# A change to a kernel

A Trainium2 kernel in raw Bass. Each change is traced through the code before it is run; then its result is given, and at the end why.

## The inputs

From the reference program:

~~~python
D_MODEL = 1024
BATCH = 1
SEQ = 512
DEPTH = 1
HEAD_DIM = 64
SWA_Q_HEADS = 8
SWA_KV_HEADS = 2
SWA_WINDOW = 128
FOX_HEADS = 8
BLOCK = 128
ROPE_THETA = 10000.0
N_EXPERTS = 32
TOP_K = 4
D_FF_EXPERT = D_MODEL
SWIGLU_LIMIT = 7.0
SWIGLU_ALPHA = 1.702
EPS = 1e-6
NEG = -1e30
ATTN_SCALE = HEAD_DIM ** -0.5
SWA_Q_W = SWA_Q_HEADS * HEAD_DIM
SWA_KV_W = SWA_KV_HEADS * HEAD_DIM
FOX_W = FOX_HEADS * HEAD_DIM
IN_SPLITS = (SWA_Q_W, SWA_KV_W, SWA_KV_W, FOX_W, FOX_W, FOX_W, FOX_HEADS, 2 * D_MODEL)
IN_W = SWA_Q_W + 2 * SWA_KV_W + 3 * FOX_W + FOX_HEADS + 2 * D_MODEL
kernel_name = "hybrid_swa_sink_fox_moe_block"
_drawn_inputs = setup_inputs
def setup_inputs(seed: int = 0) -> dict:
    key = jax.random.key(seed)
    ks = jax.random.split(key, 24)
    f32 = jnp.float32
    def nrm(k, shape, scale):
        return jax.random.normal(k, shape, f32) * scale
    L = DEPTH
    return {
        "x": nrm(ks[0], (BATCH, SEQ, D_MODEL), 1.0),
        "positions": (jnp.arange(SEQ, dtype=jnp.int32)[None, :]
                      + jax.random.randint(ks[1], (BATCH, 1), 0, 4096, dtype=jnp.int32)),
        "norm1_g": 1.0 + nrm(ks[2], (L, D_MODEL), 0.02),
        "w_in": nrm(ks[3], (L, D_MODEL, IN_W), D_MODEL ** -0.5),
        "b_forget": 3.0 + nrm(ks[4], (L, FOX_HEADS), 0.5),
        "b_gate": nrm(ks[5], (L, 2 * D_MODEL), 0.02),
        "q_norm_swa": 1.0 + nrm(ks[6], (L, HEAD_DIM), 0.02),
        "k_norm_swa": 1.0 + nrm(ks[7], (L, HEAD_DIM), 0.02),
        "sinks": nrm(ks[8], (L, SWA_Q_HEADS), 0.5),
        "q_norm_fox": 1.0 + nrm(ks[9], (L, HEAD_DIM), 0.02),
        "k_norm_fox": 1.0 + nrm(ks[10], (L, HEAD_DIM), 0.02),
        "w_o_swa": nrm(ks[11], (L, SWA_Q_W, D_MODEL), SWA_Q_W ** -0.5),
        "w_o_fox": nrm(ks[12], (L, FOX_W, D_MODEL), FOX_W ** -0.5),
        "w_out": nrm(ks[13], (L, D_MODEL, D_MODEL), D_MODEL ** -0.5),
        "norm2_g": 1.0 + nrm(ks[14], (L, D_MODEL), 0.02),
        "w_router": nrm(ks[15], (L, D_MODEL, N_EXPERTS), D_MODEL ** -0.5),
        "b_router": nrm(ks[16], (L, N_EXPERTS), 0.01),
        "w_gate_up": nrm(ks[17], (L, N_EXPERTS, D_MODEL, 2 * D_FF_EXPERT), D_MODEL ** -0.5),
        "b_gate_up": nrm(ks[18], (L, N_EXPERTS, 2 * D_FF_EXPERT), 0.01),
        "w_down": nrm(ks[19], (L, N_EXPERTS, D_FF_EXPERT, D_MODEL), D_FF_EXPERT ** -0.5),
        "b_down": nrm(ks[20], (L, N_EXPERTS, D_MODEL), 0.01),
    }
def setup_inputs(seed=0):
    import zlib
    import numpy as np
    out = dict(_drawn_inputs(seed))
    spreads = {}
    factors = {'b_gate': 4.408,
     'q_norm_swa': 3.457,
     'k_norm_swa': 3.969,
     'sinks': 31.057,
     'k_norm_fox': 3.563,
     'b_gate_up': 8.0,
     'b_down': 8.0}
    for name, (base, spread) in spreads.items():
        noise = np.random.default_rng([zlib.crc32(name.encode()), seed]).standard_normal(out[name].shape)
        drawn = base * np.exp(spread * noise) if base else spread * noise
        out[name] = __import__('jax').numpy.asarray(drawn.astype(out[name].dtype))
    for name, factor in factors.items():
        out[name] = (out[name] * factor).astype(out[name].dtype)
    return out
~~~

## The kernel

This version passes the check below. Parts that the changes do not touch are left out, as marked.

~~~python
from contextlib import ExitStack
import numpy as np
import concourse.bass as bass
from concourse import mybir
F32 = mybir.dt.float32
F32R = mybir.dt.float32r
BF16 = mybir.dt.bfloat16
I32 = mybir.dt.int32
ALU = mybir.AluOpType
ACT = mybir.ActivationFunctionType
AX = mybir.AxisListType
P = 128
HD = 64
ROPE_THETA = 10000.0
TOP_K = 4
LIMIT = 7.0
ALPHA = 1.702
EPS = 1e-6
NEG = -1e30
SCALE = HD ** -0.5
GW = 256
GROUP = 32
N_GROUPS = 3
SLOTS = GROUP * N_GROUPS
MAGIC = 12582912.0
TWO_PI = 2.0 * np.pi
# ... lines 27 to 29 left out
def bc(ap, axis, n):
    new = ap.unsqueeze(axis)
    shape = list(new.shape)
    shape[axis] = n
    return new.broadcast_to(shape)
def hybrid_block(nc, x, positions, norm1_g, w_in, b_forget, b_gate, q_norm_swa, k_norm_swa, sinks,
                 q_norm_fox, k_norm_fox, w_o_swa, w_o_fox, w_out, norm2_g, w_router, b_router,
                 w_gate_up, b_gate_up, w_down, b_down, out):
    T, D = x.shape[1:]
    NB, KD = T // P, D // P
    HF = b_forget.shape[1]
    HQ = sinks.shape[1]
    QW, FW = HQ * HD, HF * HD
    KV = (w_in.shape[2] - QW - 3 * FW - HF - 2 * D) // (2 * HD)
    KVW = KV * HD
    QKV = QW + 2 * KVW + 3 * FW
    E, F = w_gate_up.shape[1], w_down.shape[2]
    F2 = 2 * F
    assert (NB, KD, HQ, HF, KV, E, F, QKV) == (4, 8, 8, 8, 2, 32, 1024, 2304)
    KA, VA, QF = QW, QW + KVW, QW + 2 * KVW
    KF, VF = QF + FW, QF + 2 * FW
    FL, GATE = QKV, QKV + HF
    SWA_H, FOX_H = HQ + KV, 2 * HF
    N_QKV, N_GATE, N_O, N_OUT = QKV // GW, 2 * D // GW, D // GW, D // GW
    N_WIDE = N_QKV // 2
    QKV_OUT = N_WIDE + N_QKV % 2
    KH = KD // 2
    G_GATE, G_O = N_QKV, N_QKV + N_GATE
    G_OUT = G_O + N_O
    G_END = G_OUT + N_OUT
    SMALL, N_SMALL = 2 * GROUP, E // 2
    MAX_EXTRA = T * TOP_K // SMALL - 1
    LEVELS = -(-T // SMALL) - 1
    ITEMS = 2 * E + 2
    PAIRS = E // 2 - 1
    MAX_PAIRS = PAIRS + -(-MAX_EXTRA // 2)
# ... lines 66 to 70 left out
    with ExitStack() as ctx:
# ... lines 72 to 75 left out
            def __init__(self, size):
                self.start, self.end = Region.top, Region.top + size
                self.at = self.start
                Region.top = self.end
                assert self.end <= nc.sbuf_usable_end, (self.end, nc.sbuf_usable_end)
            def rewind(self, offset=0):
                self.at = self.start + offset
            def put(self, name, shape, dt=F32):
                size = int(np.prod(shape[1:])) * (2 if dt == BF16 else 4)
                t = nc.alloc_sbuf_tensor_at(name, shape, dt, offset=self.at)
                Region.offset[name] = self.at
                self.at += (size + 31) // 32 * 32
                assert self.at <= self.end, (name, self.at - self.end)
                return t
        def in_place_of(old, name, shape, dt=F32):
            return nc.alloc_sbuf_tensor_at(name, shape, dt, offset=Region.offset[old])
        K = 1024
# ... lines 93 to 121 left out
        x_tok = xreg.put("x_tok", [P, NB, D])
# ... lines 123 to 140 left out
        xg = r2.put("xg", [SLOTS, D])
        xT = r2.put("xT", [P, KD, SLOTS])
# ... lines 143 to 164 left out
        HN = SWA_H + FOX_H
        ident = const.put("ident", [P, P])
# ... lines 167 to 190 left out
        g2_near = const.put("g2_near", [P, KD])
# ... lines 192 to 226 left out
        put_even, put_even_b = in_place_of("upto", "put_even", [P, T], F32R), in_place_of("c_rows", "put_even_b", [P, T], F32R)
        put_odd = in_place_of("w_rt", "put_odd", [P, T], F32R)
# ... lines 229 to 275 left out
        gu_tok = r1.put("gu_tok", [P, N_GROUPS, F // 2])
        act_g = r1.put("act_g", [P, KD, SLOTS])
        act_u = r1.put("act_u", [P, KD, SLOTS])
        act_s = r1.put("act_s", [P, KD, SLOTS])
        gate_all = r1.put("gate_all", [P, ITEMS, 2])
        ps = ctx.enter_context(nc.psum_tensor("ps", [P, 8, 512], F32))
        xT_a = ps[:, 6, 0:5 * SLOTS].rearrange("p (k s) -> p k s", k=5)
        xT_b = ps[:, 7, 0:3 * SLOTS].rearrange("p (k s) -> p k s", k=3)
        list_v = ps[:, 3, 0:10].rearrange("p (a n) -> p a n", a=2)
        cnt_col, order_row, big_ps = ps[0:E, 4, 64:65], ps[0:1, 0, 0:E], ps[:, 0, E:2 * E]
        extra_ps = ps[:, 3, 128:128 + 3 * E].rearrange("p (a x) -> p a x", a=3)
        h2_dram = nc.dram_tensor("h2_dram", (T, D), F32, kind="Internal").ap()
        x_v = x[0].rearrange("(c p) d -> p c d", p=P)
        w_in_v = w_in[0].rearrange("(k p) n -> p k n", p=P)
        w_oa_v = w_o_swa[0].rearrange("(k p) n -> p k n", p=P)
# ... lines 291 to 294 left out
        def sem(name):
            return ctx.enter_context(nc.semaphore(name))
# ... lines 297 to 323 left out
        h2_ready, h2_stored = sem("h2_ready"), sem("h2_stored")
# ... lines 325 to 334 left out
        row_sum, gates_step = sem("row_sum"), sem("gates_step")
        sel_ready, list_ps, idx_ready, xg_in = sem("sel_ready"), sem("list_ps"), sem("idx_ready"), sem("xg_in")
        xT_ps, xT_ready = sem("xT_ps"), sem("xT_ready")
        gu_used = [sem(f"gu_used{q}") for q in range(KD // 2)]
        bank_done, rows_kept, gu_turned, gu_out = sem("bank_done"), sem("rows_kept"), sem("gu_turned"), sem("gu_out")
        g_ready, u_ready, sig_ready, gs_ready = sem("g_ready"), sem("u_ready"), sem("sig_ready"), sem("gs_ready")
        a_ready = sem("a_ready")
        dn_used = [sem(f"dn_used{j}") for j in (0, 1)]
        y_high, y_kept, put_ready = sem("y_high"), sem("y_kept"), sem("put_ready")
        sums_ps, sums_added, out_done = sem("sums_ps"), sem("sums_added"), sem("out_done")
        row_copied, turn = sem("row_copied"), sem("turn")
        x_raw, token_ready = sem("x_raw"), sem("token_ready")
        def groups(i):
            return N_GROUPS - i % 2
        def groups_before(i):
            return 3 * i - i // 2
        def lists_before(i):
            return 2 * i - i // 2
        def counted(per_pair, at, pair):
            return at if pair is None else pair * per_pair + at
        def gu_chunk(k):
            return gu_head[:, k, :] if k < 6 else gu_tail[:, k - 6, :]
        def dn_chunk(i, j):
            return (dn_odd0, dn_odd1)[j][:, :] if i % 2 else dn_even[:, j, :]
        def every_second(t):
            return slice(t // 2 * 2 * P + t % 2, (t // 2 + 1) * 2 * P, 2)
        def every_fourth(t):
            return slice(t // 4 * 4 * P + t % 4, (t // 4 + 1) * 4 * P, 4)
        units = [(c, b, h) for c in reversed(range(NB)) for b in (0, 1) for h in range(8)]
        NU = len(units)
        NP = NU // 2
        QKT = [(s, j) for s in range(4) for j in range((HQ // 2, KV, HF // 2, HF // 2)[s])]
        QKT_BANK = (4, 5, 2, 3)
        def turned(s, j):
            bank = ps[:, QKT_BANK[QKT.index((s, j)) % 4], :]
            return (qaT, kaT, qfT, kfT)[s][:, j, :], bank, (1.0, 1.0, g_fx[:, 0:1], g_fx[:, 1:2])[s]
        def width(n):
            c, fox, _ = units[n]
            return (c + 1) * P if fox else min(c + 1, 2) * P
        block = ctx.enter_context(nc.Block())
        @block.sync
        def _(sp):
            for c in range(NB):
                sp.dma_start(x_tok[:, c, :], x_v[:, c, :]).then_inc(x_in[c], 16)
            for g in range(G_END):
                if g >= 2:
# ... lines 381 to 385 left out
                elif g < G_O:
                    c0 = g * GW if g < G_GATE else GATE + (g - G_GATE) * GW
                    sp.dma_start(dst, w_in_v[:, :, c0:c0 + GW]).then_inc(s, 16)
                elif g < G_OUT:
                    c0 = (g - G_O) * GW
                    sp.dma_start(dst[:, 0:4], w_oa_v[:, :, c0:c0 + GW]).then_inc(s, 16)
                    sp.dma_start(dst[:, 4:8], w_ob_v[:, :, c0:c0 + GW]).then_inc(s, 16)
                else:
                    c0 = (g - G_OUT) * GW
                    sp.dma_start(dst, w_out_v[:, :, c0:c0 + GW]).then_inc(s, 16)
                if g == 0:
                    sp.dma_start(wfl[:, :, 0:HF], w_in_v[:, :, FL:FL + HF]).then_inc(wfl_in, 16)
# ... lines 398 to 412 left out
            def load_gu(e, q):
                src = w_gu_v[e, q] if isinstance(e, int) else w_gu_v[bass.ds(e, 1), q].rearrange("a p n -> (a p) n")
                two = gu_head[:, 2 * q:2 * q + 2, :] if q < 3 else gu_tail[:, :, :]
                sp.dma_start(two.rearrange("p a n -> p (a n)"), src).then_inc(gu_in[q], 16)
            def load_dn(e, i, j):
                src = w_dn_v[e, j] if isinstance(e, int) else w_dn_v[bass.ds(e, 1), j].rearrange("a p n -> (a p) n")
                sp.dma_start(dn_chunk(i, j), src).then_inc(dn_in[i % 2][j], 16)
# ... lines 420 to 434 left out
            e1 = sp.value_load(experts[0:1, 1:2], min_val=0, max_val=E - 1)
            sp.wait_ge(xg_in, 16)
            for j in (0, 1):
                load_dn(e1, 1, j)
            def gu_free(q, i, pair=None):
                if q < KD // 2 - 1:
                    sp.wait_ge(gu_used[q], counted(2, i, pair))
                else:
                    sp.wait_ge(bank_done, counted(5, groups_before(i), pair))
# ... lines 444 to 464 left out
            def then(ins):
                steps[0] += 1
                ins.then_inc(pool_step, 1)
                pool.wait_ge(pool_step, steps[0])
# ... lines 469 to 527 left out
            def gather(i):
                n = 2 * GROUP if i % 2 else SLOTS
                g.indirect_dma_start(out=xg[0:n, :], out_offset=None, in_=h2_dram[:, :],
                                     in_offset=bass.IndirectOffsetOnAxis(ap=idx_g[0:n, 0:1], axis=0)).then_inc(xg_in, 16)
            def put(table, n):
                g.tensor_scalar(table[:, :], token_of[:, :], put_row[:, n:n + 1], None, ALU.is_equal).then_inc(put_ready, 1)
# ... lines 534 to 584 left out
            def split_high(g):
                act.wait_ge(stage_in[g % 2], stage_waits[g])
                if g >= 2:
                    act.wait_ge(group_done, g - 1)
                sc.copy(st_h[:, g % 2], st_w[:, g % 2]).then_inc(split_hi, 1)
# ... lines 590 to 646 left out
            def keep_even_turned(m):
                act.wait_ge(pT_ps, m + 1)
                if m >= 2:
                    act.wait_ge(pv_done, m - 1)
                sc.copy(pT_sb[:, 0, 0:width(m)], ps[:, 4, 0:width(m)]).then_inc(pT_even, 1)
# ... lines 652 to 674 left out
            def keep_odd(k):
                act.wait_ge(h2T_ps, k + 1)
                sc.activation(h2T[:, k, :], ps[:, 5, :], ACT.Identity,
                              scale=vcol[:, 8 + k:9 + k]).then_inc(h2T_out[1], 1)
# ... lines 679 to 697 left out
            def keep_rows(i, pair=None):
                if i > 0:
                    act.wait_ge(gu_turned, counted(5, groups_before(i), pair))
                for n in range(groups(i)):
                    act.wait_ge(bank_done, counted(5, groups_before(i) + n + 1, pair))
                    sc.copy(gu_tok[:, n, :], ps[:, n, :]).then_inc(rows_kept, 1)
            def sigmoid(i, pair=None):
                s = slice(0, groups(i) * GROUP)
                act.wait_ge(g_ready, counted(2, i + 1, pair))
                if i > 0:
                    act.wait_ge(gs_ready, counted(2, i, pair))
                sc.activation(act_s[:, :, s], act_g[:, :, s], ACT.Sigmoid, scale=ALPHA).then_inc(sig_ready, 1)
            def weigh(i, pair=None):
                col = slice(i, i + 1) if pair is None else bass.ds(pair * 2 + i, 1)
                act.wait_ge(dn_used[1], counted(2, i + 1, pair))
                for a in (0,) if i % 2 else (0, 1):
                    ins = sc.activation(y_hi[i % 2 * 2 + a][:, :], ps[:, 4 + a, :], ACT.Identity,
                                        scale=gate_all[:, col, a:a + 1].rearrange("p a n -> p (a n)"))
                ins.then_inc(y_high, 1)
# ... lines 717 to 731 left out
        def _(dve):
            v = nc.vector
            steps = [0]
            def then(ins):
                steps[0] += 1
                ins.then_inc(dve_step, 1)
                dve.wait_ge(dve_step, steps[0])
            def split_low(g):
                dve.wait_ge(split_hi, g + 1)
                v.tensor_tensor(st_l[:, g % 2], st_w[:, g % 2], st_h[:, g % 2].bitcast(F32),
                                ALU.subtract).then_inc(split_lo, 1)
# ... lines 743 to 859 left out
            def finish_block(u):
                c, b, _ = units[8 * u]
                dve.wait_ge(probs, 8 * u + 8)
                sums = den[:, 8 * u:8 * u + 8]
                if b == 0:
                    dve.wait_ge(snk_exp, u // 2 + 1)
                    then(v.tensor_tensor(sums, sums, snk[:, :], ALU.add))
                then(v.reciprocal(rden[:, 8 * u:8 * u + 8], sums))
                dve.wait_ge(pv_done, 8 * u + 8)
                v.tensor_tensor(o_tok[:, c, b * QW:(b + 1) * QW].rearrange("p (h d) -> p h d", d=HD),
                                ps[:, 6 + b, :].rearrange("p (h d) -> p h d", d=HD),
                                bc(rden[:, 8 * u:8 * u + 8], 2, HD), ALU.mult).then_inc(o_out, 1)
# ... lines 872 to 899 left out
            def merge_low(j):
                dve.wait_ge(m_hi, j + 1)
                v.tensor_tensor(mT_l[:, j, :], merge_s[:, j % 2, :], mT_h[:, j, :].bitcast(F32),
                                ALU.subtract).then_inc(m_ready, 1)
# ... lines 904 to 923 left out
            def keep_even(k):
                dve.wait_ge(h2T_ps, k + 1)
                v.tensor_scalar(h2T[:, k, :], ps[:, 4, :], vcol[:, 8 + k:9 + k], None, ALU.mult).then_inc(h2T_out[0], 1)
# ... lines 927 to 954 left out
            least = bc(top8[:, :, TOP_K - 1], 2, E)
            v.tensor_tensor(r_ex[:, :, :], lg[:, :, :], bc(top8[:, :, 0], 2, E), ALU.subtract).then_inc(r_shifted, 1)
            v.tensor_tensor(r_eq[:, :, :], lg[:, :, :], least, ALU.is_equal)
            then(v.tensor_tensor(r_gt[:, :, :], lg[:, :, :], least, ALU.is_gt))
# ... lines 959 to 977 left out
            def item(i, pair):
                return slice(i, i + 1) if pair is None else bass.ds(pair * 2 + i, 1)
            def choose(i, e, pair=None):
                n = 1 if i % 2 else 2
                for c in range(NB):
                    ins = v.tensor_scalar(sel[:, c, 0:n], slot_of[:, 0:n, :], first_place[:, item(i, pair)],
                                          slot_tab[:, c, e], ALU.add, ALU.is_equal)
                ins.then_inc(sel_ready, 1)
            def pick(i, e, pair=None):
                dve.wait_ge(list_ps, counted(2, i, pair))
                v.tensor_copy(row_now[:, :, :], row_tab[:, :, bass.ds(e, 1), :].rearrange("p c a t -> p c (a t)"))
                choose(i, bass.ds(e, 1), pair)
            def keep_gates(i, pair=None):
                n = 1 if i % 2 else 2
                own_gates = gate_all[:, item(i, pair), 0:n].rearrange("p a n -> p (a n)")
                then_gates(v.tensor_reduce(own_gates, list_v[:, 0:n, 2:5], AX.X, ALU.add), i, 1, pair)
                then_gates(v.scalar_tensor_tensor(out=own_gates, in0=place_of[:, 0:n], scalar=low_place[:, item(i, pair)],
                                                  in1=own_gates, op0=ALU.is_ge, op1=ALU.mult), i, 2, pair)
                v.scalar_tensor_tensor(out=own_gates, in0=place_of[:, 0:n], scalar=end_place[:, item(i, pair)],
                                       in1=own_gates, op0=ALU.is_lt, op1=ALU.mult)
            def then_gates(ins, i, step, pair):
                ins.then_inc(gates_step, 1)
                dve.wait_ge(gates_step, counted(4, 2 * i + step, pair))
            def index(i, pair=None):
                n = 1 if i % 2 else 2
                dve.wait_ge(list_ps, counted(2, i + 1, pair))
                if i > 0:
                    dve.wait_ge(xg_in, counted(32, 16 * i, pair))
                v.tensor_reduce(row_f[:, 0:n], list_v[:, 0:n, 0:2], AX.X, ALU.add).then_inc(row_sum, 1)
                dve.wait_ge(row_sum, counted(2, i + 1, pair))
                v.tensor_copy(idx_g[0:2 * GROUP, :], row_f[0:2 * GROUP, 0:1])
                if i % 2 == 0:
                    v.tensor_copy(idx_g[2 * GROUP:SLOTS, :], row_f[2 * GROUP:SLOTS, 1:2])
                v.tensor_copy(row_all[:, item(i, pair), 0:n].rearrange("p a n -> p (a n)"), row_f[:, 0:n]).then_inc(idx_ready, 1)
            def move_first_rows():
                dve.wait_ge(x_raw, 1)
                v.tensor_tensor(xT[:, 0:5, :], xT_a, bc(g2_near[:, 0:5], 2, SLOTS), ALU.mult)
                v.tensor_tensor(xT[:, 5:KD, :], xT_b, bc(g2_near[:, 5:KD], 2, SLOTS), ALU.mult).then_inc(xT_ready, 1)
            def turn_rows(i, pair=None):
                rows = slice(0, groups(i) * GROUP)
                dve.wait_ge(xg_in, counted(32, 16 * i + 16, pair))
                dve.wait_ge(bank_done, counted(5, groups_before(i), pair))
                near = xg[:, :].rearrange("s (k p a) -> s p k a", p=P, a=2)
                for n in range(groups(i)):
                    s = slice(n * GROUP, (n + 1) * GROUP)
                    for q in range(4):
                        r = slice(q * GROUP, (q + 1) * GROUP)
                        ins = v.transpose(xT[r, :, s].rearrange("r (k a) s -> r k a s", a=2),
                                          near[s, r].rearrange("s p k a -> s k a p"))
                ins.then_inc(x_raw, 1)
                dve.wait_ge(x_raw, counted(2, i + 1, pair))
                v.tensor_tensor(xT[:, :, rows], xT[:, :, rows], bc(g2_near[:, :], 2, groups(i) * GROUP), ALU.mult).then_inc(xT_ready, 1)
            def activate(i, e, pair=None):
                at = bgu[:, e, :] if isinstance(e, int) else bgu[:, bass.ds(e, 1), :].rearrange("p a j -> p (a j)")
                rows = slice(0, groups(i) * GROUP)
                if i > 0:
                    dve.wait_ge(a_ready, counted(2, i, pair))
                for n in range(groups(i)):
                    s = slice(n * GROUP, (n + 1) * GROUP)
                    halves = ps[:, n, :].rearrange("p (a k s) -> p a k s", a=2, s=GROUP)
                    dve.wait_ge(gu_turned, counted(5, groups_before(i) + n + 1, pair))
                    v.tensor_tensor(act_g[:, :, s], halves[:, 0], bc(at[:, 0:KD], 2, GROUP), ALU.add)
                    ins = v.tensor_tensor(act_u[:, :, s], halves[:, 1], bc(at[:, KD:2 * KD], 2, GROUP), ALU.add)
                ins.then_inc(gu_out, 1)
                dve.wait_ge(gu_out, counted(2, i + 1, pair))
                v.tensor_scalar(act_g[:, :, rows], act_g[:, :, rows], LIMIT, None, ALU.min).then_inc(g_ready, 1)
                v.tensor_scalar(act_u[:, :, rows], act_u[:, :, rows], LIMIT, -LIMIT, ALU.min, ALU.max).then_inc(u_ready, 1)
                dve.wait_ge(sig_ready, counted(2, i + 1, pair))
                v.tensor_tensor(act_g[:, :, rows], act_g[:, :, rows], act_s[:, :, rows], ALU.mult).then_inc(gs_ready, 1)
                dve.wait_ge(gs_ready, counted(2, i + 1, pair))
                dve.wait_ge(u_ready, counted(2, i + 1, pair))
                if i > 0:
                    dve.wait_ge(dn_used[1], counted(2, i, pair))
                v.scalar_tensor_tensor(out=aT[:, :, rows], in0=act_u[:, :, rows], scalar=1.0, in1=act_g[:, :, rows],
                                       op0=ALU.add, op1=ALU.mult).then_inc(a_ready, 1)
            def keep_low(i, pair=None):
                col = slice(i, i + 1) if pair is None else bass.ds(pair * 2 + i, 1)
                dve.wait_ge(y_high, counted(2, i + 1, pair))
                for a in (0,) if i % 2 else (0, 1):
                    n = i % 2 * 2 + a
                    ins = v.scalar_tensor_tensor(out=y_lo[n][:, :], in0=ps[:, 4 + a, :],
                                                 scalar=gate_all[:, col, a:a + 1].rearrange("p a n -> p (a n)"),
                                                 in1=y_hi[n][:, :].bitcast(F32), op0=ALU.mult, op1=ALU.subtract)
                ins.then_inc(y_kept, 1)
            def add_sums(c, n):
                dve.wait_ge(sums_ps, n)
                v.tensor_tensor(x_tok[:, c, :], x_tok[:, c, :], ps[:, 6:8, :].rearrange("p h n -> p (h n)"),
                                ALU.add).then_inc(sums_added, 1)
            def add_bias(c):
                for m in (2 * c, 2 * c + 1):
                    n0 = m % 2 * 512
                    dve.wait_ge(bdn_ps, m + 1)
                    v.tensor_tensor(x_tok[:, c, n0:n0 + 512], x_tok[:, c, n0:n0 + 512], ps[:, 4 + m % 2, :],
                                    ALU.add).then_inc(bdn_out, 1)
            dve.wait_ge(slots_ready, 1)
            choose(0, slice(0, 1))
            then(v.reciprocal(zsum[:, :], zsum[:, :]))
            v.tensor_tensor(r_gt[:, :, :], r_ex[:, :, :], bc(zsum[:, :], 2, E), ALU.mult).then_inc(gates_ready, 1)
            index(0)
            dve.wait_ge(cnt_ps, 1)
# ... lines 1078 to 1095 left out
            dve.wait_ge(h2_stored, 16 * NB)
            keep_gates(0)
            add_bias(0)
            dve.wait_ge(order_ready, 1)
            e = dve.value_load(experts[0:1, 1:2], min_val=0, max_val=E - 1)
            pick(1, e)
            move_first_rows()
            then(v.scalar_tensor_tensor(out=cnt[:, :], in0=big_row[:, :], scalar=-1.0 * GROUP, in1=cnt[:, :],
                                        op0=ALU.mult, op1=ALU.add))
            then(v.tensor_tensor(over[:, :, :], bc(cnt[:, :], 2, LEVELS), bc(levels[:, :], 1, E), ALU.is_gt))
            then(v.tensor_reduce(ext[:, :], over[:, :, :], AX.X, ALU.add))
            then(v.tensor_tensor_scan(ext_in[:, :], ext[:, :], zeros[:, :], 0.0, ALU.add, ALU.add))
            then(v.tensor_tensor(ext_ex[:, :], ext_in[:, :], ext[:, :], ALU.subtract))
# ... lines 1109 to 1141 left out
            add_bias(3)
            dve.wait_ge(bdn_out, 8)
            dve.sem_inc(y_kept, 1)
            dve.sem_inc(sums_added, 1)
            index(2)
            keep_gates(2)
            turn_rows(1)
            activate(0, 0)
            n_pairs = dve.value_load(pairs[0:1, 0:1], min_val=PAIRS, max_val=MAX_PAIRS)
            with dve.Fori(0, n_pairs) as pair:
                for i in (1, 2):
                    e = dve.value_load(experts[0:1, bass.ds(pair * 2 + i, 1)], min_val=0, max_val=E - 1)
                    later = dve.value_load(experts[0:1, bass.ds(pair * 2 + (i + 2), 1)], min_val=0, max_val=E - 1)
                    pick(i + 2, later, pair)
                    if i == 2:
                        for c in range(NB):
                            add_sums(c, pair * 4 + (c + 1))
                    index(i + 2, pair)
                    keep_gates(i + 2, pair)
                    turn_rows(i + 1, pair)
                    activate(i, e, pair)
                    keep_low(i - 1, pair)
            keep_low(0, n_pairs)
            for c in range(NB):
                add_sums(c, n_pairs * 4 + (c + 1))
            e = dve.value_load(experts[0:1, bass.ds(n_pairs * 2 + 1, 1)], min_val=0, max_val=E - 1)
            activate(1, e, n_pairs)
            keep_low(1, n_pairs)
            for c in range(NB):
                dve.wait_ge(sums_added, n_pairs * 4 + (c + 2))
                add_sums(c, n_pairs * 4 + (c + 5))
        @block.tensor
        def _(pe):
            pe.wait_ge(ident_done, 1)
            pe.wait_ge(rows_in, 64)
            pe.transpose(ps[:, 6, 0:32], vec_rows[:, :], ident[0:32, 0:32]).then_inc(rows_ps, 1)
            for j in range(2 * KD):
                ins = pe.transpose(ps[:, 7, j * E:(j + 1) * E], bgu_rows[:, every_fourth(j)], ident[0:E, 0:E])
            ins.then_inc(rows_ps, 1)
            for k in range(KD):
# ... lines 1182 to 1187 left out
                ins.then_inc(hT_ps, 1)
            def rows_times_group(dst, xh, xl, wh, wl, waits):
                n = xh.shape[1]
                for k in range(n):
                    if waits:
                        pe.wait_ge(m_ready, k + 1)
                    pe.matmul(dst, xh[:, k], wh[:, k], start=(k == 0), stop=False)
                    pe.matmul(dst, xh[:, k], wl[:, k], start=False, stop=False)
                    ins = pe.matmul(dst, xl[:, k], wh[:, k], start=False, stop=(k == n - 1))
                return ins
            def group_times_rows(dst, wh, wl, xh, xl):
                n = wh.shape[1]
                for k in range(n):
                    pe.matmul(dst, wh[:, k], xh[:, k], start=(k == 0), stop=False)
                    pe.matmul(dst, wh[:, k], xl[:, k], start=False, stop=False)
                    ins = pe.matmul(dst, wl[:, k], xh[:, k], start=False, stop=(k == n - 1))
                return ins
            def token_group(bank, buffer, xh, xl, waits=False):
                for c in range(NB):
                    dst = ps[:, bank + c // 2, c % 2 * GW:(c % 2 + 1) * GW]
                    s = slice(c * P, (c + 1) * P)
                    ins = rows_times_group(dst, xh[:, :, s], xl[:, :, s], st_h[:, buffer], st_l[:, buffer],
                                           waits and c == 0)
                ins.then_inc(group_done, 1)
            def wide_half(w, half):
                k0 = half * KH
                for c in range(NB):
# ... lines 1215 to 1225 left out
            for w in range(N_WIDE):
                if w >= 2:
                    pe.wait_ge(group_out, w - 1)
                for half in (0, 1):
                    pe.wait_ge(split_lo, 2 * w + half + 1)
                    wide_half(w, half)
            pe.wait_ge(wfl_ready, 1)
# ... lines 1233 to 1245 left out
            def gate_group(b):
                for d in (0, 1):
                    s = slice(d * P, (d + 1) * P)
                    ins = group_times_rows(ps[:, 2 * b + d, :], st_h[:, b, :, s], st_l[:, b, :, s], hT_h, hT_l)
                ins.then_inc(group_done, 1)
# ... lines 1251 to 1303 left out
            def unit_transposes(n):
                pe.wait_ge(probs, n + 1)
                if n >= 2:
                    pe.wait_ge((pT_even, pT_odd)[n % 2], n // 2)
                for kb in range(width(n) // P):
                    ins = pe.transpose(ps[:, 4 + n % 2, kb * P:(kb + 1) * P], p_sb[:, n % 4, kb * P:(kb + 1) * P], ident[:, :])
                ins.then_inc(pT_ps, 1)
            def unit_values(n):
                c, fox, h = units[n]
                u, nk = n // 8, width(n) // P
                pe.wait_ge((pT_even, pT_odd)[n % 2], n // 2 + 1)
                if n % 8 == 0 and u >= 2:
                    pe.wait_ge(o_out, u - 1)
                v0 = VF + h * HD if fox else VA + h // (HQ // KV) * HD
                for kb in range(nk):
                    ins = pe.matmul(ps[:, 6 + fox, h * HD:(h + 1) * HD], pT_sb[:, n % 2, kb * P:(kb + 1) * P],
                                    tok[:, c + 1 - nk + kb, v0:v0 + HD], start=(kb == 0), stop=(kb == nk - 1))
                ins.then_inc(pv_done, 1)
# ... lines 1322 to 1354 left out
            def turn_x1(m):
                pe.wait_ge(x1_ready, m + 1)
                for k in (2 * m, 2 * m + 1):
                    if k >= 2:
                        pe.wait_ge(h2T_out[k % 2], k // 2)
                    for c in range(NB):
                        ins = pe.transpose(ps[:, 4 + k % 2, c * P:(c + 1) * P], x_tok[:, c, k * P:(k + 1) * P], ident[:, :])
                    ins.then_inc(h2T_ps, 1)
            def route(m):
                for half in (0, 1):
                    pe.wait_ge(h2T_out[half], m + 1)
                if m % 2 == 0:
                    return
                for k in range(2 * m - 2, 2 * m + 2):
                    rows = slice(k % 4 * E, (k % 4 + 1) * E)
                    ins = pe.matmul(ps[rows, 6, :], w_rt[:, k, :], h2T[:, k, :], start=(m == 1), stop=(m == N_OUT - 1))
                if m == N_OUT - 1:
                    ins.then_inc(lgT_ps, 1)
# ... lines 1373 to 1389 left out
            def keep_warm(n):
                for _ in range(n):
                    pe.matmul(ps[:, 2, :], ones_b[:, :], warm_b[:, :], start=True, stop=True)
# ... lines 1393 to 1411 left out
            def lists(i, pair=None):
                pe.wait_ge(sel_ready, counted(2, i + 1, pair))
                if i > 0:
                    pe.wait_ge(idx_ready, counted(2, i, pair))
                for a in (0,) if i % 2 else (0, 1):
                    for c in range(NB):
                        ins = pe.matmul(list_v[:, a, :], sel[:, c, a, :], row_now[:, c, :], start=(c == 0), stop=(c == NB - 1))
                ins.then_inc(list_ps, 1)
            def turn_first_rows():
                pe.wait_ge(xg_in, 16)
                for k in range(KD):
                    dst = xT_a[:, k, :] if k < 5 else xT_b[:, k - 5, :]
                    ins = pe.transpose(dst, xg[:, every_second(k)], ident[0:SLOTS, 0:SLOTS])
                ins.then_inc(x_raw, 1)
            def sums(parts, c, pair, n):
                pe.wait_ge(sums_added, n)
                for at, (table, y) in enumerate(parts):
                    for half in (y_hi[y], y_lo[y]):
                        for h in (0, 1):
                            rows = slice(h * HD, (h + 1) * HD)
                            ins = pe.matmul(ps[:, 6 + h, :], table[rows, c * P:(c + 1) * P], half[rows, :],
                                            start=(at == 0 and half is y_hi[y]),
                                            stop=(at == len(parts) - 1 and half is y_lo[y]))
                return ins
            def pair_sums(c, pair):
                if c == 0:
                    pe.wait_ge(y_kept, pair * 2 + 2)
                    pe.wait_ge(put_ready, pair * 3 + 3)
                ins = sums(((put_odd, 2), (put_even, 0), (put_even_b, 1)), c, pair, pair * 4 + (c + 1))
                ins.then_inc(sums_ps, 1)
            def bias_rows(c):
                pe.wait_ge(gateT_ready, 1)
                pe.wait_ge(b_dn_in, 2 * 16 * NB)
                for m in (2 * c, 2 * c + 1):
                    if m >= 2:
                        pe.wait_ge(bdn_out, m - 1)
                    pe.matmul(ps[:, 4 + m % 2, :], gateT[c * E:(c + 1) * E, :],
                              b_dn[m % 2][c * E:(c + 1) * E, :], start=True, stop=True).then_inc(bdn_ps, 1)
            def gate_up(i, pair=None):
                pe.wait_ge(xT_ready, counted(2, i + 1, pair))
                if i > 0:
                    pe.wait_ge(gu_out, counted(2, i, pair))
                for k in range(KD):
                    if k % 2 == 0:
                        pe.wait_ge(gu_in[k // 2], counted(32, i * 16 + 16, pair))
                    for n in range(groups(i)):
                        for j in range(4):
                            ins = pe.matmul(ps[j * GROUP:(j + 1) * GROUP, n, :], xT[:, k, n * GROUP:(n + 1) * GROUP],
                                            gu_chunk(k)[:, j * 512:(j + 1) * 512], start=(k == 0), stop=(k == KD - 1))
                        if k == KD - 1:
                            ins.then_inc(bank_done, 1)
                    if k % 2 and k < KD - 1:
                        ins.then_inc(gu_used[k // 2], 1)
                    if i == 2 and k % 2:
                        pair_sums(k // 2, pair)
                    if i == 0 and k == 1:
                        lists(1)
                    if i == 0 and k in (2, 4, 5):
                        bias_rows((k + 1) // 2)
                    if i == 0 and k == 3:
                        extras()
            def extras():
                pe.wait_ge(extra_ready, 1)
                pe.wait_ge(gates_step, 3)
                for a, col in enumerate((x_expert, x_first, x_low)):
                    ins = pe.matmul(extra_ps[:, a, :], col[:, :].broadcast_to([E, P]), eyes[0:E, :], start=True, stop=True)
                ins.then_inc(extra_ps_done, 1)
            def turn_gate_up(i, pair=None):
                for n in range(groups(i)):
                    pe.wait_ge(rows_kept, counted(5, groups_before(i) + n + 1, pair))
                    out_v = ps[:, n, :].rearrange("p (j c s) -> p c j s", j=4, c=4)
                    for c in range(4):
                        ins = pe.transpose(out_v[:, c], gu_tok[:, n, every_fourth(c)], ident[:, :])
                    ins.then_inc(gu_turned, 1)
            def down(i, pair=None):
                pe.wait_ge(a_ready, counted(2, i + 1, pair))
                pe.wait_ge(y_kept, counted(2, i + 1, pair))
                for j in (0, 1):
                    pe.wait_ge(dn_in[i % 2][j], counted(16, i // 2 * 16 + 16, pair))
                    for k in range(4):
                        for u in range(4):
                            ins = pe.matmul(ps[u * GROUP:(u + 1) * GROUP, 4, :],
                                            aT[:, 4 * j + k, u % 2 * GROUP:(u % 2 + 1) * GROUP],
                                            dn_chunk(i, j)[:, k * D + u // 2 * 512:k * D + (u // 2 + 1) * 512],
                                            start=(j == 0 and k == 0), stop=(j == 1 and k == 3))
                    if i % 2 == 0:
                        for k in (0, 2):
                            for u in range(4):
                                ku = k + u % 2
                                ins = pe.matmul(ps[u * GROUP:(u + 1) * GROUP, 5, :], aT[:, 4 * j + ku, 2 * GROUP:],
                                                dn_chunk(i, j)[:, ku * D + u // 2 * 512:ku * D + (u // 2 + 1) * 512],
                                                start=(j == 0 and k == 0), stop=(j == 1 and k == 2))
                    ins.then_inc(dn_used[j], 1)
# ... lines 1505 to 1510 left out
            pe.wait_ge(gates_ready, 1)
            pe.transpose(ps[:, 5, 0:P], r_gt[:, :, :].rearrange("p c e -> p (c e)"), ident[:, :]).then_inc(gateT_ps, 1)
            keep_warm(4)
            pe.wait_ge(ranked, 1)
            pe.matmul(order_row, tok_f[0:E, 0:1], at_place[:, :], start=True, stop=True)
            pe.matmul(big_ps, big_col[:, :].broadcast_to([E, P]), eyes[0:E, :], start=True, stop=True).then_inc(order_ps, 1)
            keep_warm(4)
            pe.wait_ge(rows0_ready, 1)
            pe.wait_ge(idx_ready, 1)
            for a in (0, 1):
                for c in range(NB):
                    ins = pe.matmul(list_v[:, a, 2:5], sel[:, c, a, :], row_tab[:, c, 0, 2:5], start=(c == 0), stop=(c == NB - 1))
            ins.then_inc(gates0_ps, 1)
            bias_rows(0)
            keep_warm(6)
            turn_first_rows()
            keep_warm(6)
            gate_up(0)
            lists(2)
            turn_gate_up(0)
            pe.wait_ge(items_ready, 1)
            n_pairs = pe.value_load(pairs[0:1, 0:1], min_val=PAIRS, max_val=MAX_PAIRS)
            with pe.Fori(0, n_pairs) as pair:
                for i in (1, 2):
                    gate_up(i, pair)
                    lists(i + 2, pair)
                    turn_gate_up(i, pair)
                    down(i - 1, pair)
            down(0, n_pairs)
            gate_up(1, n_pairs)
            for c in range(NB):
                pair_sums(c, n_pairs)
            turn_gate_up(1, n_pairs)
            down(1, n_pairs)
            pe.wait_ge(y_kept, n_pairs * 2 + 3)
            pe.wait_ge(put_ready, n_pairs * 3 + 4)
            for c in range(NB):
                sums(((put_odd, 2),), c, n_pairs, n_pairs * 4 + (c + 5)).then_inc(sums_ps, 1)
_INS = ["x", "positions", "norm1_g", "w_in", "b_forget", "b_gate", "q_norm_swa", "k_norm_swa", "sinks",
        "q_norm_fox", "k_norm_fox", "w_o_swa", "w_o_fox", "w_out", "norm2_g", "w_router", "b_router",
        "w_gate_up", "b_gate_up", "w_down", "b_down"]
def kernel(**inputs):
    import numpy as _np
    import concourse.bacc as _bacc
# ... lines 1555 to 1557 left out
    for name in _INS:
        a = _np.ascontiguousarray(inputs[name])
        arrays[f"in_{name}_dram"] = a
        args.append(nc.dram_tensor(f"in_{name}_dram", a.shape, mybir.dt.from_np(a.dtype), kind="ExternalInput").ap())
    args.append(nc.dram_tensor("out_0_dram", inputs["x"].shape, F32, kind="ExternalOutput").ap())
# ... lines 1563 to 1566 left out
~~~

## The check

Each version is built for the chip and then run in the instruction-level simulator with its race detector on. The run must end, and the outputs must be finite and agree with the reference within bounds. A version can fail by a data race, a semaphore race, a deadlock, NaN or inf, wrong values, a read of memory that it has not written, or a refusal by the build. The simulator fills memory that was never written with NaN and refuses most reads of bytes that still belong to an earlier tile.

## Change 1, to the kernel above

~~~diff
--- before.py
+++ after.py
@@ -279,9 +279,11 @@
         act_s = r1.put("act_s", [P, KD, SLOTS])
         gate_all = r1.put("gate_all", [P, ITEMS, 2])
         ps = ctx.enter_context(nc.psum_tensor("ps", [P, 8, 512], F32))
+        SUM_STEPS = (1, 3, 5, 6)
+        SUM_BANKS = (slice(3, 6, 2), slice(0, 2), slice(2, 7, 4), slice(4, 8, 3))
         xT_a = ps[:, 6, 0:5 * SLOTS].rearrange("p (k s) -> p k s", k=5)
         xT_b = ps[:, 7, 0:3 * SLOTS].rearrange("p (k s) -> p k s", k=3)
-        list_v = ps[:, 3, 0:10].rearrange("p (a n) -> p a n", a=2)
+        list_v = ps[:, 7, 320:330].rearrange("p (a n) -> p a n", a=2)
         cnt_col, order_row, big_ps = ps[0:E, 4, 64:65], ps[0:1, 0, 0:E], ps[:, 0, E:2 * E]
         extra_ps = ps[:, 3, 128:128 + 3 * E].rearrange("p (a x) -> p a x", a=3)
         h2_dram = nc.dram_tensor("h2_dram", (T, D), F32, kind="Internal").ap()
@@ -1009,24 +1011,12 @@
                 if i % 2 == 0:
                     v.tensor_copy(idx_g[2 * GROUP:SLOTS, :], row_f[2 * GROUP:SLOTS, 1:2])
                 v.tensor_copy(row_all[:, item(i, pair), 0:n].rearrange("p a n -> p (a n)"), row_f[:, 0:n]).then_inc(idx_ready, 1)
-            def move_first_rows():
-                dve.wait_ge(x_raw, 1)
-                v.tensor_tensor(xT[:, 0:5, :], xT_a, bc(g2_near[:, 0:5], 2, SLOTS), ALU.mult)
-                v.tensor_tensor(xT[:, 5:KD, :], xT_b, bc(g2_near[:, 5:KD], 2, SLOTS), ALU.mult).then_inc(xT_ready, 1)
-            def turn_rows(i, pair=None):
+            def move_rows(i, pair=None):
                 rows = slice(0, groups(i) * GROUP)
-                dve.wait_ge(xg_in, counted(32, 16 * i + 16, pair))
-                dve.wait_ge(bank_done, counted(5, groups_before(i), pair))
-                near = xg[:, :].rearrange("s (k p a) -> s p k a", p=P, a=2)
-                for n in range(groups(i)):
-                    s = slice(n * GROUP, (n + 1) * GROUP)
-                    for q in range(4):
-                        r = slice(q * GROUP, (q + 1) * GROUP)
-                        ins = v.transpose(xT[r, :, s].rearrange("r (k a) s -> r k a s", a=2),
-                                          near[s, r].rearrange("s p k a -> s k a p"))
-                ins.then_inc(x_raw, 1)
                 dve.wait_ge(x_raw, counted(2, i + 1, pair))
-                v.tensor_tensor(xT[:, :, rows], xT[:, :, rows], bc(g2_near[:, :], 2, groups(i) * GROUP), ALU.mult).then_inc(xT_ready, 1)
+                v.tensor_tensor(xT[:, 0:5, rows], xT_a[:, :, rows], bc(g2_near[:, 0:5], 2, groups(i) * GROUP), ALU.mult)
+                v.tensor_tensor(xT[:, 5:KD, rows], xT_b[:, :, rows], bc(g2_near[:, 5:KD], 2, groups(i) * GROUP),
+                                ALU.mult).then_inc(xT_ready, 1)
             def activate(i, e, pair=None):
                 at = bgu[:, e, :] if isinstance(e, int) else bgu[:, bass.ds(e, 1), :].rearrange("p a j -> p (a j)")
                 rows = slice(0, groups(i) * GROUP)
@@ -1059,10 +1049,10 @@
                                                  scalar=gate_all[:, col, a:a + 1].rearrange("p a n -> p (a n)"),
                                                  in1=y_hi[n][:, :].bitcast(F32), op0=ALU.mult, op1=ALU.subtract)
                 ins.then_inc(y_kept, 1)
-            def add_sums(c, n):
+            def add_sums(c, n, banks=SUM_BANKS[0]):
                 dve.wait_ge(sums_ps, n)
-                v.tensor_tensor(x_tok[:, c, :], x_tok[:, c, :], ps[:, 6:8, :].rearrange("p h n -> p (h n)"),
-                                ALU.add).then_inc(sums_added, 1)
+                v.tensor_tensor(x_tok[:, c, :].rearrange("p (h n) -> p h n", h=2), x_tok[:, c, :].rearrange("p (h n) -> p h n", h=2),
+                                ps[:, banks, :], ALU.add).then_inc(sums_added, 1)
             def add_bias(c):
                 for m in (2 * c, 2 * c + 1):
                     n0 = m % 2 * 512
@@ -1099,7 +1089,7 @@
             dve.wait_ge(order_ready, 1)
             e = dve.value_load(experts[0:1, 1:2], min_val=0, max_val=E - 1)
             pick(1, e)
-            move_first_rows()
+            move_rows(0)
             then(v.scalar_tensor_tensor(out=cnt[:, :], in0=big_row[:, :], scalar=-1.0 * GROUP, in1=cnt[:, :],
                                         op0=ALU.mult, op1=ALU.add))
             then(v.tensor_tensor(over[:, :, :], bc(cnt[:, :], 2, LEVELS), bc(levels[:, :], 1, E), ALU.is_gt))
@@ -1145,7 +1135,7 @@
             dve.sem_inc(sums_added, 1)
             index(2)
             keep_gates(2)
-            turn_rows(1)
+            move_rows(1)
             activate(0, 0)
             n_pairs = dve.value_load(pairs[0:1, 0:1], min_val=PAIRS, max_val=MAX_PAIRS)
             with dve.Fori(0, n_pairs) as pair:
@@ -1158,7 +1148,7 @@
                             add_sums(c, pair * 4 + (c + 1))
                     index(i + 2, pair)
                     keep_gates(i + 2, pair)
-                    turn_rows(i + 1, pair)
+                    move_rows(i + 1, pair)
                     activate(i, e, pair)
                     keep_low(i - 1, pair)
             keep_low(0, n_pairs)
@@ -1169,7 +1159,7 @@
             keep_low(1, n_pairs)
             for c in range(NB):
                 dve.wait_ge(sums_added, n_pairs * 4 + (c + 2))
-                add_sums(c, n_pairs * 4 + (c + 5))
+                add_sums(c, n_pairs * 4 + (c + 5), SUM_BANKS[c])
         @block.tensor
         def _(pe):
             pe.wait_ge(ident_done, 1)
@@ -1417,19 +1407,22 @@
                     for c in range(NB):
                         ins = pe.matmul(list_v[:, a, :], sel[:, c, a, :], row_now[:, c, :], start=(c == 0), stop=(c == NB - 1))
                 ins.then_inc(list_ps, 1)
-            def turn_first_rows():
-                pe.wait_ge(xg_in, 16)
+            def turn_rows(i, pair=None):
+                pe.wait_ge(xg_in, counted(32, 16 * i + 16, pair))
+                if i > 0:
+                    pe.wait_ge(xT_ready, counted(2, i, pair))
+                n = groups(i) * GROUP
                 for k in range(KD):
-                    dst = xT_a[:, k, :] if k < 5 else xT_b[:, k - 5, :]
-                    ins = pe.transpose(dst, xg[:, every_second(k)], ident[0:SLOTS, 0:SLOTS])
+                    dst = xT_a[:, k, 0:n] if k < 5 else xT_b[:, k - 5, 0:n]
+                    ins = pe.transpose(dst, xg[0:n, every_second(k)], ident[0:n, 0:n])
                 ins.then_inc(x_raw, 1)
-            def sums(parts, c, pair, n):
+            def sums(parts, c, n, banks=SUM_BANKS[0]):
                 pe.wait_ge(sums_added, n)
                 for at, (table, y) in enumerate(parts):
                     for half in (y_hi[y], y_lo[y]):
                         for h in (0, 1):
                             rows = slice(h * HD, (h + 1) * HD)
-                            ins = pe.matmul(ps[:, 6 + h, :], table[rows, c * P:(c + 1) * P], half[rows, :],
+                            ins = pe.matmul(ps[:, banks, :][:, h], table[rows, c * P:(c + 1) * P], half[rows, :],
                                             start=(at == 0 and half is y_hi[y]),
                                             stop=(at == len(parts) - 1 and half is y_lo[y]))
                 return ins
@@ -1437,7 +1430,7 @@
                 if c == 0:
                     pe.wait_ge(y_kept, pair * 2 + 2)
                     pe.wait_ge(put_ready, pair * 3 + 3)
-                ins = sums(((put_odd, 2), (put_even, 0), (put_even_b, 1)), c, pair, pair * 4 + (c + 1))
+                ins = sums(((put_odd, 2), (put_even, 0), (put_even_b, 1)), c, pair * 4 + (c + 1))
                 ins.then_inc(sums_ps, 1)
             def bias_rows(c):
                 pe.wait_ge(gateT_ready, 1)
@@ -1447,7 +1440,7 @@
                         pe.wait_ge(bdn_out, m - 1)
                     pe.matmul(ps[:, 4 + m % 2, :], gateT[c * E:(c + 1) * E, :],
                               b_dn[m % 2][c * E:(c + 1) * E, :], start=True, stop=True).then_inc(bdn_ps, 1)
-            def gate_up(i, pair=None):
+            def gate_up(i, pair=None, last=False):
                 pe.wait_ge(xT_ready, counted(2, i + 1, pair))
                 if i > 0:
                     pe.wait_ge(gu_out, counted(2, i, pair))
@@ -1462,8 +1455,8 @@
                             ins.then_inc(bank_done, 1)
                     if k % 2 and k < KD - 1:
                         ins.then_inc(gu_used[k // 2], 1)
-                    if i == 2 and k % 2:
-                        pair_sums(k // 2, pair)
+                    if (i == 2 or last) and k in SUM_STEPS:
+                        pair_sums(SUM_STEPS.index(k), pair)
                     if i == 0 and k == 1:
                         lists(1)
                     if i == 0 and k in (2, 4, 5):
@@ -1486,6 +1479,8 @@
             def down(i, pair=None):
                 pe.wait_ge(a_ready, counted(2, i + 1, pair))
                 pe.wait_ge(y_kept, counted(2, i + 1, pair))
+                if i == 0:
+                    pe.wait_ge(sums_added, counted(4, 1, pair))
                 for j in (0, 1):
                     pe.wait_ge(dn_in[i % 2][j], counted(16, i // 2 * 16 + 16, pair))
                     for k in range(4):
@@ -1523,10 +1518,11 @@
             ins.then_inc(gates0_ps, 1)
             bias_rows(0)
             keep_warm(6)
-            turn_first_rows()
+            turn_rows(0)
             keep_warm(6)
             gate_up(0)
             lists(2)
+            turn_rows(1)
             turn_gate_up(0)
             pe.wait_ge(items_ready, 1)
             n_pairs = pe.value_load(pairs[0:1, 0:1], min_val=PAIRS, max_val=MAX_PAIRS)
@@ -1534,18 +1530,17 @@
                 for i in (1, 2):
                     gate_up(i, pair)
                     lists(i + 2, pair)
+                    turn_rows(i + 1, pair)
                     turn_gate_up(i, pair)
                     down(i - 1, pair)
             down(0, n_pairs)
-            gate_up(1, n_pairs)
-            for c in range(NB):
-                pair_sums(c, n_pairs)
+            gate_up(1, n_pairs, last=True)
             turn_gate_up(1, n_pairs)
             down(1, n_pairs)
             pe.wait_ge(y_kept, n_pairs * 2 + 3)
             pe.wait_ge(put_ready, n_pairs * 3 + 4)
             for c in range(NB):
-                sums(((put_odd, 2),), c, n_pairs, n_pairs * 4 + (c + 5)).then_inc(sums_ps, 1)
+                sums(((put_odd, 2),), c, n_pairs * 4 + 5, SUM_BANKS[c]).then_inc(sums_ps, 1)
 _INS = ["x", "positions", "norm1_g", "w_in", "b_forget", "b_gate", "q_norm_swa", "k_norm_swa", "sinks",
         "q_norm_fox", "k_norm_fox", "w_o_swa", "w_o_fox", "w_out", "norm2_g", "w_router", "b_router",
         "w_gate_up", "b_gate_up", "w_down", "b_down"]
~~~

### Trace

**Step 1. The hunks in order.**
- PSUM views: `SUM_STEPS` and `SUM_BANKS` are new, and `list_v` moves from bank 3 columns 0:10 to bank 7 columns 320:330.
- Vector: `move_first_rows` and the Vector `turn_rows` (32×32 transposes) go. `move_rows(i)` reads `xT_a` (bank 6) and `xT_b` (bank 7) and increments `xT_ready`. The removed waits are `xg_in` and `bank_done`.
- `add_sums` takes a bank pair, default banks 3 and 5; four call sites change.
- Tensor: `turn_first_rows` becomes `turn_rows(i)`, called for every item, waiting on `xg_in` and `xT_ready` and incrementing `x_raw`.
- `sums` takes a bank pair and loses `pair`.
- `gate_up` gets `last`, and `pair_sums` moves to k in (1, 3, 5, 6).
- `down(0)` gains a wait on `sums_added`.
- The call order gains `turn_rows(1)` and `turn_rows(i + 1, pair)`; the final sums use four bank pairs and one threshold.

**Step 2. Bytes of the new views.** `xT_b` is 3·96 = 288 columns, 0:288 of bank 7. `list_v` is 320:330. The bytes are disjoint and the bank is the same. `xT_a` takes 480 of bank 6's 512 columns. All fit.

**Step 3. Accumulation in bank 7.** A `start=True` write clears the bank's bits. Do the list groups mix with the transposes? Each list group (c = 0..3) is issued consecutively, and matmuls complete in program order, so no group is open when another starts. Data written earlier survives, since only bits are cleared. Closed.

**Step 4. Legality of the new operands.** `turn_rows(1)`: n = 64, `xg[0:64, every_second(k)]` is [64, 128], the identity is [64, 64], the output [128, 64] in fp32. `move_rows` takes one PSUM input and one SBUF input. `add_sums` likewise reads one PSUM tensor. `slice(3, 6, 2)` gives 3, 5; `slice(2, 7, 4)` gives 2, 6; `slice(4, 8, 3)` gives 4, 7. Each pair has two banks. Legal.

**Step 5. `xT` and `xg` hand-over.** Removed from Vector: `bank_done`, which kept `xT` from being overwritten while `gate_up(i-1)` still read it. Tensor now issues `turn_rows(i)` after `gate_up(i-1)`, and `x_raw` is raised by the last transpose. Matmuls complete in order, so `x_raw ≥ i + 1` implies `gate_up(i-1)` has finished. The overwrite of banks 6 and 7 waits for `xT_ready ≥ i`, raised by the second multiply of `move_rows(i-1)`; Vector is a strict FIFO, and the first multiply precedes it there. Closed by `pe.wait_ge(xT_ready, counted(2, i, pair))`. The gather's own wait before refilling `xg` is in left-out lines.

**Step 6. Sum banks against `down`.** Banks 3 and 5 serve `pair_sums`; bank 5 is also `down(0)`'s. In pair 0, `gate_up(2)` reaches `pair_sums(0)` with `y_kept ≥ 2`: one from `sem_inc`, one from `keep_low(0)`, so bank 5 has been read. The next `down(0)`, in pair 1, waits for `sums_added ≥ 5`, which is the initial 1 plus four adds. In pair 0 the bound is 1, from `sem_inc`. Closed. `down(1)` writes only bank 4.

**Step 7. Does the new order deadlock?** In pair 0, i = 1: `gate_up(1)` needs `xT_ready ≥ 2`, from `move_rows(1)`, whose `x_raw ≥ 2` comes from the `turn_rows(1)` before the loop. `turn_rows(2)` needs `xT_ready ≥ 2`, already met, and `xg_in ≥ 48`, from a gather fed by `index(2)`, issued before the loop. In `gate_up(2)`, `pair_sums(1)` needs `sums_added ≥ 2`; Vector adds after `pick(4)`, which needs `list_ps ≥ 4`, raised by `lists(3)` earlier. No cycle in the printed lines.

**Step 8. Final sums.** All four wait for `sums_added ≥ 4n + 5`, meaning every pair sum is added. Banks 0, 1, 2 were read by `activate(1)`, before `keep_low(1)` raised `y_kept` to 2n + 3. The chunks use disjoint banks, so Vector adding chunk 0 from 3, 5 does not meet Tensor writing 0, 1. Closed.

**Step 9. Who reads `list_v` in bank 7 while Tensor writes bank 7?** The Trainium skill's PSUM page says that two engines at one bank and quadrant collide even at disjoint columns, and must be guarded by bank. The kernel shows that care elsewhere: `extras` waits for `gates_step ≥ 3`, the first step of `keep_gates(1)`, its last read of `list_v`, when both shared bank 3. Which wait now plays this part for the transposes?

First occurrence, item 0. Tensor writes `list_v[:, a, 2:5]` and raises `gates0_ps`, then runs `bias_rows(0)`, `keep_warm(6)` and `turn_rows(0)`, which waits only for `xg_in ≥ 16`. For k = 5, 6, 7 it writes bank 7, all partitions. Vector, after `dve.wait_ge(h2_stored, 16 * NB)`, runs `keep_gates(0)`, whose first instruction reads `list_v[:, 0:2, 2:5]` in bank 7. No printed Tensor wait names `gates_step` before `turn_rows(0)`, and `xg_in` is raised by the gather, which needs `idx_ready`, from an index earlier than `keep_gates(0)`. Lines 1078 to 1095 are left out and could order something on Vector, but not on Tensor after this read unless the gather itself waits for it.

**Step 10. The same question for item 2, without that doubt.** Tensor: `lists(2)` raises `list_ps` to 3, then `turn_rows(1)` waits for `xg_in ≥ 32` and `xT_ready ≥ 1`. Vector: `index(2)` waits for `list_ps ≥ 3` and `xg_in ≥ 32`, then reads `list_v[:, 0:2, 0:2]`; `keep_gates(2)` reads `list_v[:, 0:2, 2:5]`. Both engines are released by the same gather. `xT_ready ≥ 1` dates from `move_rows(0)`, long before. Could the gather wait for `index(2)`? No: `index(2)` itself waits for that gather, so such a wait would be a cycle. Nothing orders the transposes into bank 7 after these reads.

**Step 11. In the loop.** In pair 0, i = 1: `lists(3)`, then `turn_rows(2)` on `xg_in ≥ 48`; Vector's `index(3)` also waits for `xg_in ≥ 48` and reads bank 7. The pattern repeats every item. The reverse direction is guarded: `lists(i + 2)` follows `gate_up(i)`, which waited for `xT_ready`, so `move_rows` has left bank 7.

**Step 12. Weighing.** Space, legality, the `xT` hand-over, the sum banks and the progress of both queues hold. What stays open is bank 7: Vector's reads of `list_v` and Tensor's transposes into `xT_b` share a bank and all quadrants, released by one threshold of `xg_in`, with no semaphore from the read to the write. Values would be right byte for byte, so the forecast is a race report for a PSUM bank conflict, first at `turn_rows(0)` or `turn_rows(1)`. The remaining doubt is whether the detector works by bank at disjoint columns; the check's rule on bank conflicts suggests that it does.

Verdict before the run: it fails with a data race (chance of passing: 8 in 100).

### Result

The version failed with a data race.

~~~text
PsumBankConflict: PSUM bank conflict (core 0): PE WRITE(ps) and the earlier DVE READ(ps) both use PSUM bank 7, partitions 0-31, and nothing orders them: the earlier instruction is DVE instruction #369 and engine PE is only synchronized with DVE instructions through #366.
Prior Instruction I-2160 : DVE TensorReduce wait:S[h2_stored]>=64 out=[dt.float32@gate_all_213_set:[[132, 128], [1, 2]]] in=[dt.float32@ps_set+3906:[[4096, 128], [5, 2], [1, 3]]] op=AluOpType.add axis=AxisListType.X  update:S[gates_step]++1
Current Instruction I-5205 :  PE Matmult out=[dt.float32@ps_set+3584:[[4096, 128], [1, 96]]] in=[dt.float32@ident_103_set:[[128, 96], [1, 96]], dt.float32@xg_81_set+513:[[1024, 96], [2, 128]]] start_tensor_calc=True stop_tensor_calc=True is_transpose=True tile_size=(128, 128) tile_position=(0, 0) 
~~~

## Trying a fix

Step 9 found this: DVE #369 is `keep_gates(0)`'s TensorReduce of `list_v` (offset 3906 = 7·512 + 322), and I-5205 is `turn_rows(0)`'s transpose at 3584, bank 7. `turn_rows` must wait for `gates_step`: 1 first, then `2 * i + 3`, which covers Steps 10 and 11.

~~~diff
--- before.py
+++ after.py
@@ -1410,4 +1410,5 @@
             def turn_rows(i, pair=None):
                 pe.wait_ge(xg_in, counted(32, 16 * i + 16, pair))
+                pe.wait_ge(gates_step, counted(4, 2 * i + 3 if i > 0 else 1, pair))
                 if i > 0:
                     pe.wait_ge(xT_ready, counted(2, i, pair))
~~~

`turn_rows(i)` for i above 0 follows `lists(i + 1)`; the first step of `keep_gates(i + 1)` brings `gates_step` to 2i + 3, after `index(i + 1)`, so both reads precede the transposes. Vector reaches that step before `move_rows(i)` and needs only earlier Tensor work, so no cycle appears in printed lines. Each pair adds four steps, as `counted` assumes. The left-out Pool lines, with the earlier `pair_sums` and the gathers, remain the main risk. Chance of passing: 85 in 100.

The patched version passed the check.

The run confirms the forecast: the added wait closes the reported conflict, and no second fault follows it; the patched version was not run on a chip. The patch cures the fault in every `turn_rows` call, though the message showed only item 0's. It gives up one overlap: Tensor's transposes can no longer run beside Vector's index and first `keep_gates` step. The wait stands before all eight transposes, though only those for k = 5, 6 and 7 write bank 7. The change is kept whole.

## Why change 1 failed

The rule, from the Trainium skill's PSUM page and the run's message, is that accesses to one bank and quadrant must be ordered across engines, even at disjoint columns. Before the change the list stood in bank 3, away from the first rows' transposes in banks 6 and 7; later rows were turned on Vector itself. The page reports colliding reads mostly returning wrong data on trn2, so results on a chip could be wrong; the failing version was not run there.

The trace in hindsight. The forecast was right. Step 9 decided it and named the very pair. Its doubt over left-out lines is settled: nothing there ordered the two.

Step 1's "four call sites change" is false if read of `add_sums` alone: one of its three calls changes, and the other three changed calls on Vector are those that become `move_rows`.

Step 8 is false in "Banks 0, 1, 2 were read by `activate(1)`": `groups(1)` is 2, so it reads banks 0 and 1, and bank 2 was last read by the preceding three-group item.

Step 12 is false for a chip in "Values would be right byte for byte": the PSUM page says colliding reads mostly return wrong data. Its "the check's rule on bank conflicts" is false too: the check as printed names no such rule, and only the message shows that the detector goes by bank. Its "released by one threshold of `xg_in`" does not hold for the reported pair, where the Vector read waited on `h2_stored`.

The pairs of steps 10 and 11 were not reached by the failing run. The patched version passed with the wait covering them, but neither was tested alone. Step 5 left the gather's own wait to unprinted lines.

To carry over. When a PSUM view is moved into a bank that another engine also uses, look for an order, in one direction or the other, between each access to the view and each access of the other engine to the same bank and quadrant, even at disjoint columns. A semaphore that releases both engines orders neither after the other.
